# A change to a kernel

A Trainium2 kernel in raw Bass for eight cores. Each change is traced through the code before it is run; then its result is given, and at the end why.

## The inputs

From the reference program:

~~~python
D_MODEL = 1024
BATCH = 8
SEQ = 4096
DEPTH = 1
GRID_W = 64
EPS = 1e-6
ATTN_HEADS = 8
ATTN_KV_HEADS = 2
ATTN_HEAD_DIM = 64
ATTN_WIDTH = ATTN_HEADS * ATTN_HEAD_DIM
KV_WIDTH = ATTN_KV_HEADS * ATTN_HEAD_DIM
Q_BLOCK = 128
ROPE_THETA = 10000.0
MLSTM_HEADS = 4
MLSTM_HEAD_DIM = 128
MLSTM_WIDTH = MLSTM_HEADS * MLSTM_HEAD_DIM
MLSTM_CHUNK = 64
CONV_WIDTH = 5
N_GATES = 4 * MLSTM_HEADS
FORGET_BIAS_LO = 3.0
FORGET_BIAS_HI = 6.0
MIX_WIDTH = ATTN_WIDTH + MLSTM_WIDTH
IN_PROJ_WIDTH = ATTN_WIDTH + 2 * KV_WIDTH + 4 * MLSTM_WIDTH + N_GATES
FFN_HIDDEN = 256 * ((8 * D_MODEL + 3 * 256 - 1) // (3 * 256))
def setup_inputs(seed: int = 0) -> dict:
    key = jax.random.key(seed)
    ks = jax.random.split(key, 18)
    nrm = lambda k, shape, s: jax.random.normal(k, shape, jnp.float32) * s
    gain = lambda k, shape: 1.0 + nrm(k, shape, 0.02)
    f_bias = jnp.linspace(FORGET_BIAS_LO, FORGET_BIAS_HI, MLSTM_HEADS, dtype=jnp.float32)
    gate_offset = jnp.zeros((4, MLSTM_HEADS), jnp.float32).at[1].set(f_bias).at[3].set(f_bias)
    gate_b = (nrm(ks[10], (DEPTH, 4, MLSTM_HEADS), 0.1) + gate_offset).reshape(DEPTH, N_GATES)
    return {
        'x': nrm(ks[0], (BATCH, SEQ, D_MODEL), 1.0),
        'c': nrm(ks[1], (BATCH, D_MODEL), 1.0),
        'w_ada': nrm(ks[2], (DEPTH, D_MODEL, 6 * D_MODEL), D_MODEL ** -0.5),
        'b_ada': nrm(ks[3], (DEPTH, 6 * D_MODEL), 0.02),
        'norm_mix_g': gain(ks[4], (DEPTH, D_MODEL)),
        'w_in': nrm(ks[5], (DEPTH, D_MODEL, IN_PROJ_WIDTH), D_MODEL ** -0.5),
        'q_norm_g': gain(ks[6], (DEPTH, ATTN_HEAD_DIM)),
        'k_norm_g': gain(ks[7], (DEPTH, ATTN_HEAD_DIM)),
        'conv_w': nrm(ks[8], (DEPTH, CONV_WIDTH, 2 * MLSTM_WIDTH), CONV_WIDTH ** -0.5),
        'conv_b': nrm(ks[9], (DEPTH, 2 * MLSTM_WIDTH), 0.02),
        'gate_b': gate_b,
        'mlstm_norm_g': gain(ks[11], (DEPTH, MLSTM_WIDTH)),
        'w_out': nrm(ks[12], (DEPTH, MIX_WIDTH, D_MODEL), MIX_WIDTH ** -0.5),
        'norm_ffn_g': gain(ks[13], (DEPTH, D_MODEL)),
        'w_gate': nrm(ks[14], (DEPTH, D_MODEL, FFN_HIDDEN), D_MODEL ** -0.5),
        'w_up': nrm(ks[15], (DEPTH, D_MODEL, FFN_HIDDEN), D_MODEL ** -0.5),
        'w_down': nrm(ks[16], (DEPTH, FFN_HIDDEN, D_MODEL), FFN_HIDDEN ** -0.5),
        'final_norm_g': gain(ks[17], (D_MODEL,)),
    }
~~~

## The kernel

This version passes the check below. Parts that the changes do not touch are left out, as marked.

~~~python
import math
from contextlib import ExitStack
import numpy as np
import concourse.bass as bass
import concourse.mybir as mybir
from concourse.bass_utils import run_bass_kernel_spmd
F32 = mybir.dt.float32
BF16 = mybir.dt.bfloat16
AF = mybir.ActivationFunctionType
ALU = mybir.AluOpType
AX = mybir.AxisListType
S = 4096
D = 1024
NT = 32
NB = 8
NJ = 22
EPS = 1e-6
def build():
    nc = bass.Bass("TRN2", target_bir_lowering=False)
    pe, act, dve, pool, sp = nc.tensor, nc.scalar, nc.vector, nc.gpsimd, nc.sync
    def din(name, shape, dt=F32):
        return nc.dram_tensor(name, list(shape), dt, kind="ExternalInput").ap()
    x_d = din("x", [S, D])
    cT_d = din("cT", [128, 8])
    wada_d = din("w_ada", [12, 128, 8, 512])
# ... lines 26 to 28 left out
    win_d = din("w_in", [128, 8, 2832])
# ... lines 30 to 39 left out
    wd_d = din("w_down", [128, NJ, 1024])
    fng_d = din("fngb", [128, 1024])
    ident_d = din("ident", [128, 128])
    triu_d = din("triu", [128, 128])
    tril_d = din("tril", [128, 128])
# ... lines 45 to 53 left out
    wg_s = nc.dram_tensor("wg_s", [NJ * 128, 1024], BF16).ap()
    wu_s = nc.dram_tensor("wu_s", [NJ * 128, 1024], BF16).ap()
    with ExitStack() as es:
        def sb(stack, name, shape, dt):
            return stack.enter_context(nc.sbuf_tensor("s_" + name, list(shape), dt))
        def sem(name):
            return es.enter_context(nc.semaphore(name))
        def sems(name, n):
            return [sem("%s%d" % (name, i)) for i in range(n)]
        psall = es.enter_context(nc.psum_tensor("psall", [128, 4096], F32))
        psall_b = psall.bitcast(BF16)
        ps = [psall[:, i * 512:(i + 1) * 512] for i in range(8)]
# ... lines 66 to 71 left out
        masku = sb(es, "masku", [128, 128], BF16)
        maskl = sb(es, "maskl", [128, 128], BF16)
# ... lines 74 to 90 left out
        mrow = sb(es, "mrow", [1, 512], F32)
        wo = sb(es, "wo", [128, 8, 1024], BF16)
        wo_in, gv_out = sem("wo_in"), sem("gv_out")
        sh1, sh2 = modT[:, 0:8], modT[:, 24:32]
        const_pool = sem("const_pool")
        const_sp = sem("const_sp")
        dve_const = sem("dve_const")
        cond_done = sem("cond_done")
        ada_row, ada_mrow, ada_col, ada_mod = (sem(n) for n in ("ada_row", "ada_mrow", "ada_col", "ada_mod"))
        mk_s = sem("mk_s")
        def pe_ada_row(n, wbuf, bank):
            for k in range(8):
                mm = pe.matmul(bank[0:1, :], cond[:, k:k + 1], wbuf[:, k, :], start=(k == 0), stop=(k == 7))
            mm.then_inc(ada_row, 1)
        def pe_ada_col(n, bank):
            pe.wait_ge(ada_mrow, n + 1)
            for q in range(4):
                mm = pe.matmul(bank[:, q:q + 1], mrow[0:1, q * 128:(q + 1) * 128], ones_f[0:1, 0:1], start=True, stop=True)
# ... lines 109 to 120 left out
        with ExitStack() as pm:
            KT = sb(pm, "KT", [128, S], BF16)
            Vaug = sb(pm, "Vaug", [128, NT, 2, 64], BF16)
# ... lines 124 to 132 left out
            with ExitStack() as p1:
                win = sb(p1, "win", [128, 8, 2832], BF16)
# ... lines 135 to 155 left out
                qk_st = [sb(p1, "qk_st%d" % i, [128, 512], BF16) for i in range(4)]
# ... lines 157 to 164 stand in the diff
                pe_q, pe_kv, act_qk, pool_kv, pool_t, pool_rs = (sem(n) for n in ("pe_q", "pe_kv", "act_qk", "pool_kv", "pool_t", "pool_rs"))
                dve_r, dve_qn, pe_qkT, act_T = (sem(n) for n in ("dve_r", "dve_qn", "pe_qkT", "act_T"))
                pe_fm, act_fm, pe_v, dve_v, pe_conv, act_conv = (sem(n) for n in ("pe_fm", "act_fm", "pe_v", "dve_v", "pe_conv", "act_conv"))
                pool_edge, dve_dg, dve_ones = sem("pool_edge"), sem("dve_dg"), sem("dve_ones")
# ... lines 169 to 186 left out
                def sp_stage1():
# ... lines 188 to 200 left out
                    def load_trig(b):
                        if b >= 2:
                            sp.wait_ge(dve_r, 36 * (b - 1))
                        sp.dma_start(out=cos_t[b % 2][:], in_=cos_d[:, 4 * b:4 * b + 4, :]).then_inc(trig_in[b % 2], 16)
                        sp.dma_start(out=sin_t[b % 2][:], in_=sin_d[:, 4 * b:4 * b + 4, :]).then_inc(trig_in[b % 2], 16)
# ... lines 206 to 209 left out
                    def store_conv(n):
# ... lines 211 to 223 stand in the diff
                        if tb == NB:
# ... lines 225 to 230 left out
                        if tb < NB:
                            sp.wait_ge(dve_v, 4 * tb + 4)
                            if tb + 2 < NB:
                                load_trig(tb + 2)
                            for h in range(4):
                                sp.dma_start(out=vm_s[h][:, 4 * tb:4 * tb + 4, :], in_=v_st[tb % 2][:, h]).then_inc(v_out[tb % 2], 16)
                            for o in range(4):
                                sp.wait_ge(act_fm, 12 * tb + 9 + o)
# ... lines 239 to 247 stand in the diff
                        pool.wait_ge(act_sq, 4 * b + 4)
                        pool.tensor_scalar(rstd[:, sl], ssp[:, sl], 1.0 / D, EPS, op0=ALU.mult, op1=ALU.add).then_inc(pool_xs, 1)
# ... lines 250 to 263 stand in the diff
                    for p in range(NT):
                        i, tb, ti = p % 3, p // 4, p % 4
                        pool.wait_ge(act_qk, 2 * p + 2)
                        pool.tensor_copy(Vaug[:, p], qkf[i][:, 640:768].rearrange("p (g d) -> p g d", g=2)).then_inc(pool_kv, 1)
                        pool.tensor_tensor(out=GT[:, p, :], in0=qkf[i][:, 768:784], in1=gateb[:], op=ALU.add).then_inc(pool_kv, 1)
                        pool.wait_ge(dve_r, 9 * p + 3)
                        pool.tensor_scalar(ss10[i][:], ss10[i][:], 1.0 / 64, EPS, op0=ALU.mult, op1=ALU.add).then_inc(pool_t, 1)
                        pool.wait_ge(pool_t, p + 1)
                        pool.tensor_tensor(out=ss10[i][:], in0=ss10[i][:], in1=nhalf[:, 0:10], op=ALU.pow).then_inc(pool_rs, 1)
                        if ti == 1 and tb:
# ... lines 274 to 277 left out
                                pool.wait_ge(pe_conv, 8 * (tb - 1))
# ... lines 279 to 284 stand in the diff
                    pe.wait_ge(const_pool, 16)
                    pe.wait_ge(dve_const, 4)
                    pe.wait_ge(cond_done, 1)
                    def turn_x(b, u):
                        bank = psb[u] if b == 0 else psb[0]
                        pe.wait_ge(dve_xn, 4 * b + 4)
                        if b:
                            pe.wait_ge(dve_hT, 2 * (4 * b + u))
                        for kk in range(2):
                            k = 2 * u + kk
                            for i in range(4):
# ... lines 296 to 309 stand in the diff
                        if p:
# ... lines 311 to 314 left out
                    def feature(tb, f):
# ... lines 316 to 318 left out
                        for k in range(8):
                            mm = pe.matmul(ps[4 + n % 2][:, :], win[:, k, FMC + f * 128:FMC + (f + 1) * 128], hT[tb % 2][:, k, :], start=(k == 0), stop=(k == 7))
# ... lines 321 to 337 left out
                    for tb in range(NB):
                        pe.wait_ge(dve_hT, 8 * (tb + 1))
                        for ti in range(4):
# ... lines 341 to 346 left out
                            for k in range(8):
                                mm = pe.matmul(ps[2][:, :], hT[tb % 2][:, k, tsl], win[:, k, 0:512], start=(k == 0), stop=(k == 7))
# ... lines 349 to 351 left out
                            for k in range(8):
                                mm = pe.matmul(ps[3][:, 0:272], hT[tb % 2][:, k, tsl], win[:, k, 512:784], start=(k == 0), stop=(k == 7))
                            mm.then_inc(pe_kv, 1)
# ... lines 355 to 360 stand in the diff
                                pe.wait_ge(win_in[2], 16)
# ... lines 362 to 369 stand in the diff
                                for f in ((), (0, 1), (2, 3, 4, 5, 6), (7,))[ti]:
# ... lines 371 to 379 stand in the diff
                    for f in range(4, 8):
                        conv(8 * (NB - 1) + f)
                    turn_qk(NT - 1)
                def act_stage1():
                    act.wait_ge(c_in, 16)
                    act.activation(out=cond[:], in_=cTt[:], func=AF.Silu).then_inc(cond_done, 1)
                    def square(tt):
                        act.wait_ge(x_in[tt % 4], 16 * (tt // 4 + 1))
                        if tt:
                            act.wait_ge(act_sq, tt)
                        act.activation(out=junkp[:], in_=xp[tt % 4][:], func=AF.Square, accum_out=ssp[:, tt:tt + 1]).then_inc(act_sq, 1)
                    def turned(p):
# ... lines 392 to 396 left out
                        act.copy(out=KT[:, p * 128:(p + 1) * 128], in_=psb[1][:, 512:640]).then_inc(act_T, 1)
                    def conv(n):
# ... lines 399 to 401 left out
                            act.wait_ge(v_out[0], 64 * (NB // 2))
# ... lines 403 to 409 stand in the diff
                        for ti in range(4):
# ... lines 411 to 416 left out
                            act.copy(out=qkf[i][:, 0:512], in_=ps[2][:, :]).then_inc(act_qk, 1)
                            act.wait_ge(pe_kv, p + 1)
                            act.copy(out=qkf[i][:, 512:784], in_=ps[3][:, 0:272]).then_inc(act_qk, 1)
                            if ti < 2:
                                for f in range(4 * ti, 4 * ti + 4):
# ... lines 422 to 427 left out
                                    act.copy(out=raw[tb % 2][:, f, 2:514], in_=ps[4 + n % 2][:, :]).then_inc(act_fm, 1)
                            if p >= 2:
                                turned(p - 2)
# ... lines 431 to 438 stand in the diff
                            act.wait_ge(pe_fm, n + 1)
                            if tb:
                                act.wait_ge(so_out[o], 16 * tb)
                            act.activation(out=so_st[o][:], in_=ps[4 + n % 2][:, :], func=AF.Sigmoid).then_inc(act_fm, 1)
# ... lines 443 to 448 left out
                def dve_stage1():
# ... lines 450 to 464 left out
                    def turned_x(b, u):
                        bank = psb[u] if b == 0 else psb[0]
                        dve.wait_ge(pe_xT, 4 * b + u + 1)
                        for kk in range(2):
                            k = 2 * u + kk
                            dve.tensor_scalar(hT[b % 2][:, k, :], bank[:, kk * 512:(kk + 1) * 512], scale1[:, k:k + 1], sh1[:, k:k + 1],
                                              op0=ALU.mult, op1=ALU.add).then_inc(dve_hT, 1)
# ... lines 472 to 487 left out
                    dve_ada_col(0, ps[5])
                    norm_x(0)
                    for n in range(1, 4):
                        dve_ada_row(n, ps[4])
                        dve_ada_col(n, ps[5])
                    dve_mk_scale(scale1, 8, gmixT, 0)
                    dve.wait_ge(mk_s, 2)
                    for u in range(4):
                        turned_x(0, u)
                    dve.wait_ge(rope_in, 80)
# ... lines 498 to 504 stand in the diff
                            for f in range(8):
                                for k5 in range(5):
                                    dve.tensor_scalar(Dg[:, f, k5, :], ident[:], convw[:, f, k5:k5 + 1], None, op0=ALU.mult).then_inc(dve_dg, 1)
# ... lines 508 to 511 left out
                        dve.tensor_tensor(out=sqb[:], in0=qk, in1=qk, op=ALU.mult).then_inc(dve_r, 1)
                        dve.tensor_tensor(out=qg[:], in0=qk, in1=g10[:], op=ALU.mult).then_inc(dve_r, 1)
# ... lines 514 to 520 left out
                        for a in range(2):
                            cosa = cos_t[tb % 2][:, ti, a * 16:(a + 1) * 16].unsqueeze(1).unsqueeze(1).broadcast_to([128, 10, 2, 16])
                            sina = sin_t[tb % 2][:, ti, a * 16:(a + 1) * 16].unsqueeze(1).unsqueeze(1).broadcast_to([128, 10, 2, 16])
                            dve.tensor_tensor(out=v5(tcs[:])[:, :, a], in0=v5(qg[:])[:, :, a], in1=cosa, op=ALU.mult).then_inc(dve_r, 1)
                            dve.tensor_tensor(out=v5(tsn[:])[:, :, a], in0=v5(qg[:])[:, :, a], in1=sina, op=ALU.mult).then_inc(dve_r, 1)
                        dve.wait_ge(dve_r, r0 + 7)
                        dve.tensor_tensor(out=v5(qk)[:, :, :, 0, :], in0=v5(tcs[:])[:, :, :, 0, :], in1=v5(tsn[:])[:, :, :, 1, :], op=ALU.subtract).then_inc(dve_r, 1)
                        dve.tensor_tensor(out=v5(qk)[:, :, :, 1, :], in0=v5(tcs[:])[:, :, :, 1, :], in1=v5(tsn[:])[:, :, :, 0, :], op=ALU.add).then_inc(dve_r, 1)
                        if p:
# ... lines 530 to 537 stand in the diff
                g2b = sb(p2, "g2b", [128, 1024], F32)
                fngb = sb(p2, "fngb", [128, 1024], F32)
                mb = sb(p2, "mb", [128, 8, 512], BF16)
                xt5 = sb(p2, "xt5", [128, 2048], F32)
# ... lines 542 to 546 left out
                wa2 = xt5.bitcast(BF16)[:, :].rearrange("p (k n) -> p k n", k=8)
# ... lines 548 to 572 left out
                wa2_in, out_in, bw_in, sig_in = sem("wa2_in"), sems("out_in", 3), sems("bw_in", 3), sems("sig_in", 2)
                den_w, den_r, rec_w, rec_r = (sem(n) for n in ("den_w", "den_r", "rec_w", "rec_r"))
                yst_out, y4_out, wcast = sems("yst_out", 2), sems("y4_out", 2), sem("wcast")
                dve_dsb, dve_dsum = sem("dve_dsb"), sem("dve_dsum")
                pe_S, act_exp, pe_PV, dve_osb, dve_rec, pool_yst = (sem(n) for n in ("pe_S", "act_exp", "pe_PV", "dve_osb", "dve_rec", "pool_yst"))
# ... lines 578 to 584 stand in the diff
                NS, T0, NI = 512, 4, 160
                third = {-1: ("kt_b", 0)}
# ... lines 587 to 647 left out
                def sp_stage2():
# ... lines 649 to 692 left out
                    for T in range(NS):
# ... lines 694 to 705 left out
                        if T == 330:
                            sp.wait_ge(gv_out, 32)
                            sp.dma_start(out=g1b[:], in_=gv_s[0:1, :].broadcast_to([128, 1024])).then_inc(g1_in, 16)
                            sp.dma_start(out=g2b[:], in_=gv_s[1:2, :].broadcast_to([128, 1024])).then_inc(fng_in, 16)
                            sp.dma_start(out=fngb[:], in_=fng_d).then_inc(fng_in, 16)
                        if T == 350:
                            sp.wait_ge(ada_row, 12)
                            for i in range(2):
                                sp.dma_start(out=xt5[:, i * 1024:(i + 1) * 1024], in_=x_d[i * 128:(i + 1) * 128, :]).then_inc(x5_in[i], 16)
                        if T == 462:
                            for i in range(2):
# ... lines 717 to 722 stand in the diff
                        if kind == "first" and I % 8 == 4:
# ... lines 724 to 738 left out
                def pool_stage2():
# ... lines 740 to 749 left out
                    def states(I):
                        w, i, out, fw, bw = of_item(I)
                        if fw:
# ... lines 753 to 756 left out
                            pool.tensor_scalar(Cf[:, (i + 1) % 4, :], Pf[i % 2][:], EG[:, 0, i, j:j + 1], 0.0, op0=ALU.mult, op1=ALU.add).then_inc(pool_cf, 1)
                        if bw:
# ... lines 759 to 762 left out
                            pool.tensor_scalar(Cb[w % 2][:, c - 1, :], Pb[i % 2][:], EG[:, 1, c, w:w + 1], 0.0, op0=ALU.mult, op1=ALU.add).then_inc(pool_cb, 1)
                    pool.wait_ge(pe_fm, 12 * NB)
                    for part in range(4):
                        load_wa(4, part)
# ... lines 767 to 772 stand in the diff
                            load_wo(T // 8 - 48)
# ... lines 774 to 776 left out
                        if kind == "third" and 1 <= I % 8 <= 4 and third.get(I // 8 * 8, ("", 0))[0] == "ada_row" and I // 8 + 2 < 12:
# ... lines 778 to 790 left out
                def pe_stage2():
# ... lines 792 to 898 left out
                    def first_proj(m):
                        hf_, k = m // 8, m % 8
                        if m == 0:
                            pe.wait_ge(wo_in, 64)
                            pe.wait_ge(mb_in, 16)
                            pe.wait_ge(dve_y4, 16)
                        if m == 8:
                            pe.wait_ge(dve_osb, 31)
                        mm = pe.matmul(ps[7 - 3 * hf_][:, :], mb[:, k, 0:128], wo[:, k, hf_ * 512:(hf_ + 1) * 512], start=(k == 0), stop=(k == 7))
                        if k == 7:
                            mm.then_inc(pe_o, 1)
                    pe.wait_ge(const_pool, 48)
                    pe.wait_ge(act_T, 2 * NT)
                    scores(0)
                    pe.wait_ge(act_qk, 2 * NT)
                    scores(1)
                    pe.wait_ge(act_conv, 8 * NB)
                    pe.wait_ge(act_gate, 3)
                    for d, tri in ((0, triu), (1, tril)):
                        pe.matmul(ps[7 - d][:, 0:128], tri[:], LP[:, d].rearrange("p c h -> p (c h)"), start=True, stop=True).then_inc(pe_gate, 1)
                    pe.wait_ge(act_fm, 12 * NB)
                    pe.matmul(ps[5][:, 0:256], ones_f[:], LP[:].rearrange("p d c h -> p (d c h)"), start=True, stop=True).then_inc(pe_gate, 1)
                    scores(2)
                    for T in range(NS):
# ... lines 923 to 964 left out
                def dve_stage2():
# ... lines 966 to 1013 left out
                    def third_step(I):
# ... lines 1015 to 1017 left out
                        if kind == "kt_b":
                            j, c0 = n // 4, 8 * (3 - n % 4)
# ... lines 1020 to 1024 left out
                        elif kind == "kt_f":
                            og = n - 4
                            j, c0 = og // 4, 8 * (og % 4)
# ... lines 1028 to 1043 left out
                    def finish(I):
# ... lines 1045 to 1062 left out
                        elif part == 1:
                            dve.tensor_tensor(out=hb[:], in0=H[:, :, 1, 0:128], in1=rr[:, :, 1:2].broadcast_to([128, 8, 128]), op=ALU.mult).then_inc(dve_fin, 1)
                        elif part == 2:
                            dve.wait_ge(dve_fin, f0 + 7)
                            dve.tensor_tensor(out=hf[:], in0=hf[:], in1=hb[:], op=ALU.add).then_inc(dve_fin, 1)
                        elif part == 4:
                            dve.wait_ge(pool_hq, 3 * og + 1)
                            dve.tensor_reduce(out=ssh[:], in_=hb[:], axis=AX.X, op=ALU.add).then_inc(dve_fin, 1)
                        elif part == 5:
                            dve.wait_ge(pool_hq, 3 * og + 3)
                            if og:
# ... lines 1074 to 1079 stand in the diff
                            dve_mk_scale(scale2, 32, gffnT, 1)
                        if T >= 16 and T % 16 == 7:
                            reciprocals(T // 16 - 1)
                        if T >= T0 - 1:
# ... lines 1084 to 1089 left out
                                third_step(I)
                            if fin_item(T) is not None:
# ... lines 1092 to 1107 stand in the diff
                xn = [Vflat[:, i * 1024:(i + 1) * 1024] for i in range(4)]
                wd_in = sem("wd_in")
                wg_in, wu_in, ot_out = sems("wg_in", 4), sems("wu_in", 4), sems("ot_out", 2)
# ... lines 1111 to 1118 stand in the diff
                        eng.wait_ge(y4_out[i], 16 * 8)
                sq_order = [(5, t) for t in range(4)]
                for tb in range(NB):
# ... lines 1122 to 1127 left out
                            sq_order.append((6, 4 * tb + ti))
# ... lines 1129 to 1159 stand in the diff
                        for n in range(max(4, NJ * tb), NJ * (tb + 1)):
                            load_w(n)
                        if tb + 1 < NB:
                            load_mix(tb + 1)
                            for ti in range(4):
                                load_x5(4 * tb + 4 + ti)
                def pool_stage5():
                    def rstd5(tt):
                        pool.wait_ge(act_sq5, sq_place[(5, tt)] + 1)
                        pool.tensor_scalar(ss[:, tt:tt + 1], ss[:, tt:tt + 1], 1.0 / D, EPS, op0=ALU.mult, op1=ALU.add).then_inc(pool_n5, 1)
                        pool.wait_ge(pool_n5, 2 * tt + 1)
                        pool.tensor_tensor(out=ss[:, tt:tt + 1], in0=ss[:, tt:tt + 1], in1=nhalf[:, 0:1], op=ALU.pow).then_inc(pool_n5, 1)
                    def rstd6(tt):
                        pool.wait_ge(act_sq5, sq_place[(6, tt)] + 1)
                        pool.tensor_scalar(ss3[:, tt:tt + 1], ss3[:, tt:tt + 1], 1.0 / D, EPS, op0=ALU.mult, op1=ALU.add).then_inc(pool_n6, 1)
                        pool.wait_ge(pool_n6, 2 * tt + 1)
                        pool.tensor_tensor(out=ss3[:, tt:tt + 1], in0=ss3[:, tt:tt + 1], in1=nhalf[:, 0:1], op=ALU.pow).then_inc(pool_n6, 1)
# ... lines 1177 to 1187 stand in the diff
                        if kind == 5:
                            rstd5(tt)
# ... lines 1190 to 1197 left out
                def pe_stage5():
                    def out_proj(tt):
# ... lines 1200 to 1202 left out
                        for hf_ in range(2):
                            if tt >= 4:
                                bank = 7 - hf_
                                pe.wait_ge(dve_r1, 3 * (tt - 1) + hf_ + 1)
                            else:
                                bank = (7, 4)[hf_] if tt == 2 else (6, 5)[hf_]
# ... lines 1209 to 1277 left out
                def act_stage5():
                    def square(kind, tt):
                        src = x1[:, (tt // 4) % 2, tt % 4, :] if kind == 5 else x2t[tt % 2][:]
                        m = sq_place[(kind, tt)]
                        if kind == 5:
                            act.wait_ge(dve_r1, 3 * tt + 3)
                        else:
                            act.wait_ge(dve_x2, 3 * tt + 3)
                        if m:
                            act.wait_ge(act_sq5, m)
                        act.activation(out=junk[:], in_=src, func=AF.Square, accum_out=(ss if kind == 5 else ss3)[:, tt:tt + 1]).then_inc(act_sq5, 1)
# ... lines 1289 to 1299 left out
                    for tb in range(NB):
                        for j in range(NJ):
                            n = NJ * tb + j
                            act.wait_ge(pe_g, n + 1)
                            if n >= 2:
                                act.wait_ge(dve_hid, n - 1)
                            act.activation(out=sg[n % 2][:], in_=ps[2 * (j % 2)][:, :], func=AF.Silu).then_inc(act_sg, 1)
                        for kind, tt in sq_order[4:]:
                            if (kind == 5 and tt // 4 == tb + 1) or (kind == 6 and tt // 4 == tb):
# ... lines 1309 to 1327 stand in the diff
                            dve.wait_ge(pe_xT5, tt // 4 * 4)
                        dve.tensor_scalar(xn[tt % 4][:], x1[:, (tt // 4) % 2, tt % 4, :], ss[:, tt:tt + 1], None, op0=ALU.mult).then_inc(dve_xn5, 1)
                    def turned(b):
                        for u in (1, 3):
                            dve.wait_ge(pe_xT5, 4 * b + u + 1)
                            for kk in range(2):
                                k = 2 * u + kk
                                dve.tensor_scalar(h2T[:, k, :], psb[u][:, kk * 512:(kk + 1) * 512], scale2[:, k:k + 1], sh2[:, k:k + 1],
                                                  op0=ALU.mult, op1=ALU.add).then_inc(ev5_dve, 1)
                    def gated(tt, hf_):
                        hs = slice(hf_ * 512, (hf_ + 1) * 512)
                        dve.wait_ge(pe_d, 2 * tt + hf_ + 1)
                        if tt < 2 and hf_ == 0:
                            dve.wait_ge(pool_yst, 32)
                            dve.wait_ge(den_w, 64 * 32)
                        elif hf_ == 0:
                            dve.wait_ge(ot_out[tt % 2], 16 * (tt // 2))
                        dve.tensor_tensor(out=x2t[tt % 2][:, hs], in0=ps[4 + hf_][:, :], in1=g2b[:, hs], op=ALU.mult).then_inc(dve_x2, 1)
                    def residual2(tt):
                        dve.wait_ge(dve_x2, 3 * tt + 2)
                        dve.tensor_tensor(out=x2t[tt % 2][:], in0=x2t[tt % 2][:], in1=x1[:, (tt // 4) % 2, tt % 4, :], op=ALU.add).then_inc(dve_x2, 1)
                    def final(tt):
# ... lines 1350 to 1357 stand in the diff
                        norm1(tt)
# ... lines 1359 to 1361 left out
                    dve.wait_ge(fng_in, 32)
                    for tb in range(NB):
                        for j in range(NJ):
                            n = NJ * tb + j
                            dve.wait_ge(act_sg, n + 1)
                            dve.wait_ge(pe_u, n + 1)
# ... lines 1368 to 1467 left out
~~~

## The check

Each version is built for the chip and then run in the instruction-level simulator with its race detector on. The run must end, and the outputs must be finite and agree with the reference within bounds. A version can fail by a data race, a semaphore race, a deadlock, NaN or inf, wrong values, a read of memory that it has not written, or a refusal by the build. The simulator fills memory that was never written with NaN and refuses most reads of bytes that still belong to an earlier tile. The race detector takes semaphore waits and drains, with what follows from them, as order. Queue order serves between TensorE's matmuls and transposes, except in the row-tile case below; on another engine it does not order a compute instruction's write after an earlier compute instruction's read, whatever the distance. It also counts as data races, when nothing orders them, two engines on one PSUM bank and 32-partition quadrant, reads included; two matmuls from different row tiles of one tiling mode into one bank and quadrant; and two Pool instructions in which different Q7 cores both read or both write the same 16 partitions, the cores being counted from each operand's start partition. A wait on an engine's compute instruction covers its earlier compute instructions. Most reads of SBUF or PSUM bytes last written under another tensor's name are refused, padding included.

## Change 1, to the kernel above

~~~diff
--- before.py
+++ after.py
@@ -157,8 +157,9 @@
                 so_st = [sb(p1, "so_st%d" % i, [128, 512], BF16) for i in range(4)]
                 v_st = [sb(p1, "v_st%d" % i, [128, 4, 4, 129], BF16) for i in range(2)]
                 wa = [raw[i][:].rearrange("p a b -> p (a b)")[:, 0:4096].rearrange("p (k n) -> p k n", k=8) for i in range(2)]
+                wa += [KT[:].rearrange("p (k n) -> p k n", k=8), Vaug[:].rearrange("p c g d -> p (c g d)").rearrange("p (k n) -> p k n", k=8)]
                 QC, FMC, VMC = 0, 784, 2320
-                wa_in, win_in, x_in = sems("wa_in", 2), sems("win_in", 4), sems("x_in", 4)
+                wa_in, win_in, x_in = sems("wa_in", 4), sems("win_in", 5), sems("x_in", 4)
                 c_in, rope_in, trig_in = sem("c_in"), sem("rope_in"), sems("trig_in", 2)
                 qk_out, so_out, v_out, q_out = sems("qk_out", 4), sems("so_out", 4), sems("v_out", 2), sems("q_out", 2)
                 act_sq, pool_xs, dve_xn, pe_xT, dve_hT = (sem(n) for n in ("act_sq", "pool_xs", "dve_xn", "pe_xT", "dve_hT"))
@@ -211,13 +212,14 @@
                         sp.wait_ge(act_conv, n + 1)
                         sp.dma_start(out=qk_s[n % 8][:, (n // 8) * 512:(n // 8 + 1) * 512], in_=conv_st(n)).then_inc(qk_out[n % 4], 16)
                     load_trig(0)
-                    load_trig(1)
                     sp.dma_start(out=g10[:], in_=g10_d).then_inc(rope_in, 16)
                     sp.dma_start(out=gateb[:], in_=gateb_d).then_inc(rope_in, 16)
                     sp.dma_start(out=triu[:], in_=triu_d).then_inc(rope_in, 16)
                     sp.dma_start(out=tril[:], in_=tril_d).then_inc(rope_in, 16)
                     sp.dma_start(out=mng[:], in_=mng_d).then_inc(rope_in, 16)
+                    sp.wait_ge(win_in[1], 16)
                     load_x(1)
+                    load_trig(1)
                     for tb in range(NB + 1):
                         if tb + 2 < NB:
                             load_x(tb + 2)
@@ -239,9 +241,10 @@
                                 sp.dma_start(out=so_s[o][:, tb * 512:(tb + 1) * 512], in_=so_st[o][:]).then_inc(so_out[o], 16)
                 def pool_stage1():
                     pool.dma_start(out=ident[:], in_=ident_d).then_inc(const_pool, 16)
-                    for n in range(2):
+                    for n in range(4):
                         pool.dma_start(out=wa[n], in_=wada_d[n]).then_inc(wa_in[n], 16)
-                    pool.dma_start(out=win[:, :, 0:784], in_=win_d[:, :, 0:784]).then_inc(win_in[0], 16)
+                    for i, (c0, c1) in enumerate(((0, 784), (784, 1296), (2320, 2832), (1296, 1808), (1808, 2320))):
+                        pool.dma_start(out=win[:, :, c0:c1], in_=win_d[:, :, c0:c1]).then_inc(win_in[i], 16)
                     pool.wait_ge(dve_const, 4)
                     def x_rstd(b):
                         sl = slice(4 * b, 4 * b + 4)
@@ -250,14 +253,8 @@
                         pool.wait_ge(pool_xs, 2 * b + 1)
                         pool.tensor_tensor(out=rstd[:, sl], in0=rstd[:, sl], in1=nhalf[:, 0:4], op=ALU.pow).then_inc(pool_xs, 1)
                     x_rstd(0)
-                    for n in range(2, 4):
-                        pool.wait_ge(ada_row, n - 1)
-                        pool.dma_start(out=wa[n % 2], in_=wada_d[n]).then_inc(wa_in[n % 2], 16)
-                    for i, (c0, c1) in enumerate(((784, 1808), (2320, 2832), (1808, 2320))):
-                        pool.dma_start(out=win[:, :, c0:c1], in_=win_d[:, :, c0:c1]).then_inc(win_in[i + 1], 16)
                     pool.dma_start(out=masku[:], in_=triu_d).then_inc(const_pool, 16)
                     pool.dma_start(out=maskl[:], in_=tril_d).then_inc(const_pool, 16)
-                    x_rstd(1)
                     pool.wait_ge(rope_in, 80)
                     pool.wait_ge(ada_row, 4)
                     pool.memset(raw[0][:, :, 0:2], 0.0).then_inc(pool_edge, 1)
@@ -279,6 +276,8 @@
                             pool.tensor_copy(now[:, :, 0:2], old[:, :, 512:514]).then_inc(pool_edge, 1)
                             if tb == NB - 1:
                                 pool.memset(now[:, :, 514:516], 0.0).then_inc(pool_edge, 1)
+                        if p == 0:
+                            x_rstd(1)
                         if ti == 3 and tb + 2 < NB:
                             x_rstd(tb + 2)
                 def pe_stage1():
@@ -296,14 +295,15 @@
                                 tr = pe.transpose(bank[:, kk * 512 + i * 128:kk * 512 + (i + 1) * 128], xnp[i][:, k * 128:(k + 1) * 128], ident[:])
                         tr.then_inc(pe_xT, 1)
                     for n in range(4):
-                        pe.wait_ge(wa_in[n % 2], 16 * (n // 2 + 1))
+                        if n == 2:
+                            for u in range(4):
+                                turn_x(0, u)
+                        pe.wait_ge(wa_in[n], 16)
                         if n:
                             pe.wait_ge(ada_mod, n)
-                        pe_ada_row(n, wa[n % 2], ps[4])
+                        pe_ada_row(n, wa[n], ps[4])
                         pe_ada_col(n, ps[5])
                     pe.wait_ge(ada_mod, 4)
-                    for u in range(4):
-                        turn_x(0, u)
                     def turn_qk(p):
                         i = p % 3
                         pe.wait_ge(dve_qn, p + 1)
@@ -355,6 +355,8 @@
                             if p == 0:
                                 pe.wait_ge(win_in[1], 16)
                             if ti < 2:
+                                if p == 1:
+                                    pe.wait_ge(win_in[3], 16)
                                 for f in range(4):
                                     feature(tb, 4 * ti + f)
                             if p == 0:
@@ -362,8 +364,8 @@
                             values(p)
                             if p >= 2:
                                 turn_qk(p - 2)
-                            if tb + 1 < NB:
-                                turn_x(tb + 1, ti)
+                            if tb + 1 < NB and (tb or ti):
+                                turn_x(tb + 1, ti if tb else ti - 1)
                             if tb:
                                 if tb == 1 and ti == 1:
                                     pe.wait_ge(dve_dg, 40)
@@ -371,9 +373,11 @@
                                     conv(8 * (tb - 1) + f)
                             if ti == 3:
                                 if tb == 0:
-                                    pe.wait_ge(win_in[3], 16)
+                                    pe.wait_ge(win_in[4], 16)
                                 for f in range(8, 12):
                                     feature(tb, f)
+                                if tb == 0:
+                                    turn_x(1, 3)
                     for f in range(4):
                         conv(8 * (NB - 1) + f)
                     turn_qk(NT - 2)
@@ -403,7 +407,7 @@
                         elif 4 <= n < 8 * NB - 4:
                             act.wait_ge(qk_out[n % 4], 16 * (n // 4))
                         act.activation(out=conv_st(n), in_=ps[6 + m % 2][:, :], func=AF.Silu, bias=convb[:, n % 8:n % 8 + 1]).then_inc(act_conv, 1)
-                    for tt in range(8):
+                    for tt in range(4):
                         square(tt)
                     act.wait_ge(const_sp, 80)
                     for tb in range(NB):
@@ -431,8 +435,11 @@
                             if tb:
                                 for f in ((), (0, 1), (2, 3, 4, 5, 6), (7,))[ti]:
                                     conv(8 * (tb - 1) + f)
+                            if p == 0:
+                                for i2 in range(4):
+                                    square(4 + i2)
                             if tb + 2 < NB:
-                                for i2 in ((), (0,), (1, 2), (3,))[ti]:
+                                for i2 in (((), (0,), (1, 2), (3,)) if tb else ((), (), (0, 1), (2, 3)))[ti]:
                                     square(4 * (tb + 2) + i2)
                         for o in range(4):
                             n = 12 * tb + 8 + o
@@ -498,7 +505,7 @@
                     for p in range(NT):
                         i, tb, ti = p % 3, p // 4, p % 4
                         r0 = 9 * p
-                        if ti == 0 and tb + 1 < NB:
+                        if (ti == 0 and tb or p == 1) and tb + 1 < NB:
                             norm_x(tb + 1)
                         if p == 2:
                             dve.wait_ge(const_pool, 16)
@@ -530,8 +537,10 @@
                             scale_qk(p - 1)
                         if ti < 2:
                             values(p)
-                        if tb + 1 < NB:
-                            turned_x(tb + 1, ti)
+                        if tb + 1 < NB and (tb or ti):
+                            turned_x(tb + 1, ti if tb else ti - 1)
+                        if p == 3:
+                            turned_x(1, 3)
                     scale_qk(NT - 1)
             with ExitStack() as p2:
                 g1b = sb(p2, "g1b", [128, 1024], F32)
@@ -578,7 +587,7 @@
                 pe_kt, dve_kt, pe_p1, dve_sm, dve_sf, dve_sb = (sem(n) for n in ("pe_kt", "dve_kt", "pe_p1", "dve_sm", "dve_sf", "dve_sb"))
                 pool_cf, pool_cb, pe_num, dve_raw = (sem(n) for n in ("pool_cf", "pool_cb", "pe_num", "dve_raw"))
                 dve_fin, pool_hq, pe_yt, dve_y4 = (sem(n) for n in ("dve_fin", "pool_hq", "pe_yt", "dve_y4"))
-                mb_in, g1_in, fng_in, x5_in = sem("mb_in"), sem("g1_in"), sem("fng_in"), sems("x5_in", 2)
+                mb_in, g1_in, fng_in, x5_in = sem("mb_in"), sem("g1_in"), sem("fng_in"), sems("x5_in", 4)
                 pe_den = sem("pe_den")
                 FP = 495
                 FB, FBb = ps[7], psb[7]
@@ -717,6 +726,13 @@
                                 sp.wait_ge(yst_out[i], 16 * 2)
                             sp.wait_ge(y4_out[0], 16 * 7)
                             sp.dma_start(out=mb[:], in_=mixv[:, :, 0:512]).then_inc(mb_in, 16)
+                        if T == 497:
+                            sp.wait_ge(wcast, 16 * 44)
+                            wait_M_left(sp)
+                            for n in range(4):
+                                load_w(n)
+                            for tt in range(2, 4):
+                                load_x5(tt)
                         if T < T0:
                             continue
                         kind, I = fill_at(T)
@@ -767,6 +783,11 @@
                     for T in range(T0, NS):
                         if T >= 16 and T % 16 == 14:
                             scale_y(T // 16 - 1)
+                        if T == 498:
+                            pool.wait_ge(wcast, 16 * 44)
+                            wait_M_left(pool)
+                        if 498 <= T < 509:
+                            load_wd(T - 498)
                         if T % 8 == 5 and 4 <= T // 8 < 48:
                             cast_ffn(T // 8 - 4)
                         if T % 8 == 5 and 48 <= T // 8 < 52:
@@ -1074,6 +1095,9 @@
                                 dve.wait_ge(pe_yt, og)
                             dve.tensor_tensor(out=hn[:], in0=hf[:], in1=ssh[:].unsqueeze(2).broadcast_to([128, 8, 128]), op=ALU.mult).then_inc(dve_fin, 1)
                     for T in range(NS):
+                        if T == NS - 1:
+                            wait_M_left(dve)
+                            residual1(0)
                         if T % 16 == 15:
                             out_copies(T // 16)
                         if T == 300:
@@ -1092,16 +1116,16 @@
                                 finish(fin_item(T))
                 pA.close()
                 p5 = p2.enter_context(ExitStack())
-                wdT = sb(p5, "wdT", [128, NJ, 1024], BF16)
+                hid = sb(p5, "hid", [128, NJ, 512], BF16)
                 wgt = [sb(p5, "wgt%d" % i, [128, 1024], BF16) for i in range(4)]
                 wut = [sb(p5, "wut%d" % i, [128, 1024], BF16) for i in range(4)]
                 x1 = sb(p5, "x1", [128, 2, 4, 1024], F32)
-                hid = sb(p5, "hid", [128, NJ, 512], BF16)
+                wdT = sb(p5, "wdT", [128, NJ, 1024], BF16)
                 junk = sb(p5, "junk5", [128, 1024], BF16)
                 sg = [sb(p5, "sg%d" % i, [128, 512], F32) for i in range(2)]
                 ss = sb(p5, "ss5", [128, NT], F32)
                 ss3 = sb(p5, "ss35", [128, NT], F32)
-                xt = [xt5[:, i * 1024:(i + 1) * 1024] for i in range(2)]
+                xt = [xt5[:, i * 1024:(i + 1) * 1024] for i in range(2)] + [x1[:, 1, i, :] for i in range(2, 4)]
                 x2t = [Osb2, dsb2]
                 h2T = KT[:].rearrange("p (k t) -> p k t", k=8)
                 Vflat = Vaug[:].rearrange("p c g d -> p (c g d)")
@@ -1111,8 +1135,7 @@
                 pe_g, pe_u, act_sg, dve_hid = sem("pe_g"), sem("pe_u"), sem("act_sg"), sem("dve_hid")
                 pe_o, dve_r1, act_sq5, pool_n5, dve_xn5, pe_xT5 = (sem(n) for n in ("pe_o", "dve_r1", "act_sq5", "pool_n5", "dve_xn5", "pe_xT5"))
                 ev5_act, ev5_dve, pe_d, dve_x2, pool_n6, dve_ot = (sem(n) for n in ("ev5_act", "ev5_dve", "pe_d", "dve_x2", "pool_n6", "dve_ot"))
-                def wait_A_left(eng):
-                    eng.wait_ge(pe_den, NS)
+                def wait_M_left(eng):
                     eng.wait_ge(dve_y4, 16)
                     eng.wait_ge(pool_hq, 48)
                     for i in range(2):
@@ -1129,31 +1152,31 @@
                     if tb + 1 < NB:
                         sq_order.append((6, 4 * tb + 3))
                 sq_place = {u: m for m, u in enumerate(sq_order)}
+                def x_slot(tt):
+                    return tt if tt < 4 else tt % 2
+                def x_at(tt):
+                    return xt[x_slot(tt)]
+                def load_x5(tt):
+                    if tt >= 4:
+                        sp.wait_ge(dve_r1, 3 * (tt - (2 if tt >= 6 else 4)) + 3)
+                    sp.dma_start(out=x_at(tt), in_=x_d[tt * 128:(tt + 1) * 128, :]).then_inc(x5_in[x_slot(tt)], 16)
+                def load_wd(q):
+                    pool.dma_start(out=wdT[:, q * 2:q * 2 + 2, :], in_=wd_d[:, q * 2:q * 2 + 2, :]).then_inc(wd_in, 16)
+                def load_w(n):
+                    j = n % NJ
+                    if n >= 4:
+                        sp.wait_ge(pe_g, n - 3)
+                    sp.dma_start(out=wgt[n % 4][:], in_=wg_s[j * 128:(j + 1) * 128, :]).then_inc(wg_in[n % 4], 16)
+                    if n >= 4:
+                        sp.wait_ge(pe_u, n - 3)
+                    sp.dma_start(out=wut[n % 4][:], in_=wu_s[j * 128:(j + 1) * 128, :]).then_inc(wu_in[n % 4], 16)
                 def sp_stage5():
-                    def load_w(n):
-                        j = n % NJ
-                        if n >= 4:
-                            sp.wait_ge(pe_g, n - 3)
-                        sp.dma_start(out=wgt[n % 4][:], in_=wg_s[j * 128:(j + 1) * 128, :]).then_inc(wg_in[n % 4], 16)
-                        if n >= 4:
-                            sp.wait_ge(pe_u, n - 3)
-                        sp.dma_start(out=wut[n % 4][:], in_=wu_s[j * 128:(j + 1) * 128, :]).then_inc(wu_in[n % 4], 16)
                     def load_mix(tb):
                         sp.wait_ge(pe_o, 8 * tb)
                         if tb == 1:
                             for i in range(2):
                                 sp.wait_ge(yst_out[i], 16 * 16)
                         sp.dma_start(out=mb[:], in_=mixv[:, :, tb * 512:(tb + 1) * 512]).then_inc(mb_in, 16)
-                    def load_x5(tt):
-                        sp.wait_ge(dve_r1, 3 * (tt - 2) + 3)
-                        sp.dma_start(out=xt[tt % 2][:], in_=x_d[tt * 128:(tt + 1) * 128, :]).then_inc(x5_in[tt % 2], 16)
-                    wait_A_left(sp)
-                    for n in range(2):
-                        load_w(n)
-                    for tt in range(2, 4):
-                        load_x5(tt)
-                    for n in range(2, 4):
-                        load_w(n)
                     spread_rec(31)
                     store_y(31)
                     for tb in range(NB):
@@ -1177,11 +1200,8 @@
                     def store(tt):
                         pool.wait_ge(dve_ot, tt + 1)
                         pool.dma_start(out=out_d[tt * 128:(tt + 1) * 128, :], in_=x2t[tt % 2][:]).then_inc(ot_out[tt % 2], 16)
-                    wait_A_left(pool)
-                    for q in range(11):
-                        pool.dma_start(out=wdT[:, q * 2:q * 2 + 2, :], in_=wd_d[:, q * 2:q * 2 + 2, :]).then_inc(wd_in, 16)
-                        if 1 <= q < 5:
-                            rstd5(q - 1)
+                    for tt in range(4):
+                        rstd5(tt)
                     scale_y(31)
                     stored = 0
                     for kind, tt in sq_order[4:]:
@@ -1309,19 +1329,19 @@
                                 if kind == 6 and tt % 4 == 3 and tb + 1 < NB:
                                     turned(tb + 1)
                                 square(kind, tt)
+                def residual1(tt):
+                    xb, ti = (tt // 4) % 2, tt % 4
+                    if tt == 0:
+                        dve.wait_ge(g1_in, 16)
+                    for hf_ in range(2):
+                        hs = slice(hf_ * 512, (hf_ + 1) * 512)
+                        dve.wait_ge(pe_o, 2 * tt + hf_ + 1)
+                        bank = 7 - hf_ if tt >= 4 else (7, 6, 7, 6)[tt] if hf_ == 0 else (4, 5, 4, 5)[tt]
+                        dve.tensor_tensor(out=x1[:, xb, ti, hs], in0=ps[bank][:, :], in1=g1b[:, hs], op=ALU.mult).then_inc(dve_r1, 1)
+                    dve.wait_ge(dve_r1, 3 * tt + 2)
+                    dve.wait_ge(x5_in[tt % 4], 16 * (tt // 4 + 1))
+                    dve.tensor_tensor(out=x1[:, xb, ti, :], in0=x1[:, xb, ti, :], in1=xt[tt % 4][:], op=ALU.add).then_inc(dve_r1, 1)
                 def dve_stage5():
-                    def residual1(tt):
-                        xb, ti = (tt // 4) % 2, tt % 4
-                        if tt == 0:
-                            dve.wait_ge(g1_in, 16)
-                        for hf_ in range(2):
-                            hs = slice(hf_ * 512, (hf_ + 1) * 512)
-                            dve.wait_ge(pe_o, 2 * tt + hf_ + 1)
-                            bank = 7 - hf_ if tt >= 4 else (7, 6, 7, 6)[tt] if hf_ == 0 else (4, 5, 4, 5)[tt]
-                            dve.tensor_tensor(out=x1[:, xb, ti, hs], in0=ps[bank][:, :], in1=g1b[:, hs], op=ALU.mult).then_inc(dve_r1, 1)
-                        dve.wait_ge(dve_r1, 3 * tt + 2)
-                        dve.wait_ge(x5_in[tt % 2], 16 * (tt // 2 + 1))
-                        dve.tensor_tensor(out=x1[:, xb, ti, :], in0=x1[:, xb, ti, :], in1=xt[tt % 2][:], op=ALU.add).then_inc(dve_r1, 1)
                     def norm1(tt):
                         dve.wait_ge(pool_n5, 2 * tt + 2)
                         if tt >= 4:
@@ -1350,8 +1370,6 @@
                         dve.wait_ge(pool_n6, 2 * tt + 2)
                         dve.scalar_tensor_tensor(out=x2t[tt % 2][:], in0=x2t[tt % 2][:], scalar=ss3[:, tt:tt + 1], in1=fngb[:],
                                                  op0=ALU.mult, op1=ALU.mult).then_inc(dve_ot, 1)
-                    wait_A_left(dve)
-                    residual1(0)
                     for tt in range(4):
                         if tt < 3:
                             residual1(tt + 1)
~~~

### Trace

1. The diff, in order.
- `wa` gains two views, on `KT` and `Vaug`. `wa_in` becomes four semaphores and `win_in` five.
- SP stage 1: `load_x(1)` and `load_trig(1)` now follow `sp.wait_ge(win_in[1], 16)`.
- Pool stage 1: all four `wa` loads and five `win` pieces are issued first. `x_rstd(1)` moves to p == 0.
- PE stage 1: `turn_x(0, u)` moves before n == 2. `turn_x(1, ...)` shifts one ti later, with u = 3 at the end of p = 3. Waits on `win_in[3]` and `win_in[4]` change.
- ACT stage 1: squares 4..7 move to p == 0, and squares 8..11 to ti 2 and 3.
- DVE stage 1: `norm_x(1)` moves to p == 1, and `turned_x(1, ...)` shifts likewise.
- Stage 2: `x5_in` becomes four. SP at T == 497 loads weights and x tiles 2 and 3. Pool loads `wdT` from T = 498 to 508. DVE runs `residual1(0)` at T = 511.
- Stage 5 tiles: `hid` and `wdT` change places. `xt` gets slots 2 and 3, inside `x1[:, 1, 2]` and `x1[:, 1, 3]`. `wait_A_left` becomes `wait_M_left`, without `pe_den`.
- `load_x5` and `load_w` move to the shared scope, and `x_slot`, `x_at` and `load_wd` are new there. `residual1` moves too and indexes `xt` and `x5_in` by `tt % 4`.

2. The new `wa` views. `KT` is [128, 4096] bf16, so k = 8 gives n = 512. `Vaug` holds 32 * 2 * 64 = 4096, the same. Could Pool overwrite `Vaug[:, 0]` while PE still reads `wa[3]`? Pool passes `pool.wait_ge(ada_row, 4)` before its p loop, and `ada_row` reaches 4 on the last matmul of row n = 3. ACT writes `KT` in `turned(p - 2)`, from p = 2, of transposes PE issues after its four rows. Writer and reader share tensor names, so both views close.

3. The `win` pieces. `FMC` is 784, so f = 0..3 needs 784 to 1296 (piece 1), f = 4..7 needs 1296 to 1808 (piece 3), and f = 8..11 needs 1808 to 2320 (piece 4). Values need 2320 to 2832 (piece 2). PE waits `win_in[1]` at p = 0, `win_in[2]` before `values`, `win_in[3]` at p == 1, and `win_in[4]` at ti == 3. Each piece is covered. SP's wait on `win_in[1]` depends only on Pool DMAs that sit ahead of Pool's first printed wait in that function, so it is no cycle.

4. `turn_x(0, u)` before rows 2 and 3. Does DVE reach `norm_x(0)` without needing row 1? The order is `dve_ada_col(0, ps[5])`, then `norm_x(0)`, then row 1. PE issues rows 0 and 1 first, then waits `dve_xn` at 4. DVE needs row 0, which exists, plus Pool's `x_rstd(0)` from squares 0..3. The transposes use banks 0 to 3 and the ada rows banks 4 and 5. DVE evacuates with `turned_x(0, u)` after the `mk_s` wait, and PE stage 1 reaches its first product only after `dve_hT` 8. No cycle.

5. Block 1 of x. ACT squares 4..7 at p = 0 take `act_sq` to 8. Pool at the end of p = 0 runs `x_rstd(1)`, waiting `act_sq` 8; DVE runs `norm_x(1)` at p = 1; PE runs `turn_x(1, 0)` at p = 1. For u = 0 PE waits `dve_hT` 2*(4+0) = 8, for u = 2 it waits 12, and for u = 3 it waits 14. DVE drains u = 0, 1, 2 at p = 1, 2, 3 and then u = 3 at p == 3. PE emits u = 3 after features 8..11, which depend on ACT, not on DVE reaching p = 4. `pe.wait_ge(dve_hT, 16)` at tb = 1 is satisfied by those eight evacuations.

6. ACT squares 8..11. `load_x(2)` is issued by SP at tb = 0; its waits are left out. A slot can be freed after `norm_x(1)` at p = 1, and ACT asks for x tile 8 only at ti = 2. `x_rstd(2)` stays at p = 3 and waits `act_sq` 12, which ACT's p = 3 pass reaches. No printed line makes a cycle.

7. The stage 2 tail. `residual1(0)` at T = 511 waits `pe_o` 1 and 2, raised by `first_proj` at m = 7 and m = 15, into `ps[7]` and `ps[4]`. The bank expression for tt = 0 gives 7 and 4, matching. `first_proj(8)` waits `dve_osb` 31; `out_copies(30)` is at T = 495, ahead of T = 511 on DVE. `x5_in[0]` gets 16 at T == 350. This closes on the printed lines, except that the step index of each `first_proj` is left out.

8. Memory freed early. `wait_M_left` drops `pe_den`, so the new tiles `wgt`, `wut`, `x1` and `wdT` must lie clear of live attention buffers, with `hid` first as the spacer. The order of tiles in the old scope is left out, so overlap cannot be settled. The printed waits on `dve_y4`, `pool_hq` and `y4_out` cover the mLSTM side.

9. The x tiles of stage 5, by hand. Writer:
- `return tt if tt < 4 else tt % 2`, with `.then_inc(x5_in[x_slot(tt)], 16)`.
- T == 350 loads tiles 0 and 1: `x5_in[0]` = 16, `x5_in[1]` = 16. T == 497 loads tiles 2 and 3: `x5_in[2]` = 16, `x5_in[3]` = 16.
- tt = 4 goes to slot 0 (`x5_in[0]` = 32), after `dve_r1` 3. tt = 5 goes to slot 1 (`x5_in[1]` = 32), after 6. tt = 6 goes to slot 0 again (`x5_in[0]` = 48), after `dve_r1` 3*(6-2)+3 = 15. tt = 7 takes `x5_in[1]` to 48.

Reader: `dve.wait_ge(x5_in[tt % 4], 16 * (tt // 4 + 1))` and `in1=xt[tt % 4][:]`.
- tt = 0..3: semaphores 0..3 at 16, met.
- tt = 4: `x5_in[0]` >= 32, met. tt = 5: `x5_in[1]` >= 32, met.
- tt = 6: `x5_in[2]` >= 32. What raises `x5_in[2]` a second time?

10. Following that question. `load_x5` is the only printed path for tiles from 2 on, and `x_slot` never returns 2 or 3 for tt >= 4. `x5_in[2]` therefore stays at 16. DVE stops inside `residual1(6)`, after its two multiplies: `dve_r1` reaches 3*6 + 2 = 20 and not 21. ACT's square of tile 6 waits `dve_r1` 21, Pool's `rstd5(6)` follows that square, and block 1 of the feed-forward needs `norm1(6)`. Nothing downstream can free it. Could an omitted line increment `x5_in[2]`? The printed loader and the call `load_x5(4 * tb + 4 + ti)` account for blocks 1 to 7, so a second source would be unexpected.

11. Slot 2 is also `x1[:, 1, 2, :]`, and tile 6 has xb = 1 and ti = 2, so its own product is written into those bytes. Tile 2's read ended earlier on DVE, covered by the chain to `dve_r1` 9. Had the wait passed, the add would read its own output as x. The wait stops that from being reached.

12. Ranking. The stall at `residual1(6)` is certain on every schedule: the reader's slot and count follow `tt % 4`, while the loader's follow `x_slot`. The possible overlap in step 8 is unsettled and would come earlier if real, but nothing printed shows it. Stage 1 holds by the lines above. The forecast is a run that stops with DVE waiting on `x5_in[2]` for a value of 32 that never comes.

Verdict before the run: it deadlocks (chance of passing: 3 in 100).

### Result

The version failed with a semaphore race.

~~~text
SemaphoreRace: Pool (I-26918) increments semaphore 103:const_pool from 16 to 32 and is not ordered after PE (I-43)'s wait for it >= 16, which can be met by Pool (I-26903) (incremented it to 16) and also by this update: on hardware the wait may pass after either.
~~~

## Trying a fix

PE's wait for `const_pool` >= 16 needs the `ident` load, but Pool's next update, 16 to 32, is the `masku` load. Before the change, Pool waited for `ada_row` 1 and 2 before `masku`; PE raises those after that wait. The change deleted them, and what remains, `dve_const` and the squares behind `x_rstd(0)`, orders `masku` neither after PE's wait nor after the landing of `ident`. A repair can supply one of the two orders. Waiting on Pool for `const_pool` 16 before `masku` supplies the second, and also serves DVE's wait for 16 at p == 2, while the loads stay early. Separately, steps 9 and 10 hold: `residual1(6)` asks `x5_in[2]` for 32, while `load_x5(6)` raises `x5_in[0]` to 48. Reader and loader must share `x_slot`.

~~~diff
--- before.py
+++ after.py
@@ -254,4 +254,5 @@
                         pool.tensor_tensor(out=rstd[:, sl], in0=rstd[:, sl], in1=nhalf[:, 0:4], op=ALU.pow).then_inc(pool_xs, 1)
                     x_rstd(0)
+                    pool.wait_ge(const_pool, 16)
                     pool.dma_start(out=masku[:], in_=triu_d).then_inc(const_pool, 16)
                     pool.dma_start(out=maskl[:], in_=tril_d).then_inc(const_pool, 16)
@@ -1340,6 +1341,6 @@
                         dve.tensor_tensor(out=x1[:, xb, ti, hs], in0=ps[bank][:, :], in1=g1b[:, hs], op=ALU.mult).then_inc(dve_r1, 1)
                     dve.wait_ge(dve_r1, 3 * tt + 2)
-                    dve.wait_ge(x5_in[tt % 4], 16 * (tt // 4 + 1))
-                    dve.tensor_tensor(out=x1[:, xb, ti, :], in0=x1[:, xb, ti, :], in1=xt[tt % 4][:], op=ALU.add).then_inc(dve_r1, 1)
+                    dve.wait_ge(x5_in[x_slot(tt)], 16 * max(1, tt // 2))
+                    dve.tensor_tensor(out=x1[:, xb, ti, :], in0=x1[:, xb, ti, :], in1=x_at(tt), op=ALU.add).then_inc(dve_r1, 1)
                 def dve_stage5():
                     def norm1(tt):
~~~

Both mask loads now follow the landing of `ident`, which Pool issued first, so the new wait cannot form a cycle. The x counts match: 16 for tiles 0 to 3, 32 for 4 and 5, 48 for 6 and 7, then 16 more per pair. What remains is the unsettled placement of the stage 5 tiles after `pe_den` was dropped, together with waits in left-out lines; either could show a second fault, but no printed line does. Chance of passing: 77 in 100.

The patched version passed the check.

The run confirms that the race message is gone and that the patched version ends with correct outputs; it was not run on a chip. The patch cures both faults: Pool's new wait orders the mask loads after `ident`, and reader and loader now share `x_slot`. It gives up the overlap of the mask loads, and of what Pool does next, with the landing of `ident`. The two hunks ran together, so neither is proven alone.

## Why change 1 failed

The deciding rule is the message's: an increment that a wait did not count, but that can also meet it, must be ordered after the wait, or after the increments that the wait counted. Before the change, the loop's `pool.wait_ge(ada_row, n - 1)` protected these lines; `pool.wait_ge(ada_row, 4)` stands too late, after the mask loads.

The rule of the second fault: a reader must take its slot and its count from the mapping that the loader uses.

A chip can be harmed by a wait of this kind. The Trainium skill's DMA page says that two DMAs in flight on one semaphore can fill a count before the first has landed, and that queue order does not help. No chip was run.

The trace in hindsight. No step visited `const_pool`. Step 1 recorded the new load order of the Pool hunk but not the deleted `pool.wait_ge(ada_row, n - 1)`. Step 2 then leaned on `pool.wait_ge(ada_row, 4)` without noting that it stands after `pool.dma_start(out=masku[:], in_=triu_d).then_inc(const_pool, 16)`. Step 3 checked the `win` pieces only. Step 12's "Stage 1 holds by the lines above" is therefore false. Setting `pe.wait_ge(const_pool, 16)` beside the three `.then_inc(const_pool, 16)` lines, and asking what held the second back, would have shown the race.

The stall of steps 9 and 10 is a real second fault by the printed arithmetic. The first run reported the race and not this stall, so step 12's forecast and the verdict of a deadlock are not what was seen. The pass of the patched version also settles the overlap that step 8 left open: the check found none.

To carry over. When a change deletes a block that contains waits, list every later increment of a shared semaphore that those waits held back, and check each against a smaller threshold waited for elsewhere. A certain stall late in the kernel does not settle which fault is met first.
